# A change to a kernel

A Trainium2 kernel in raw Bass. Each change is traced through the code before it is run; then its result is given, and at the end why.

## The inputs

From the reference program:

~~~python
D_MODEL = 1024
BATCH = 1
SEQ = 512
DEPTH = 2
D_MIX = D_MODEL
W_CONV = D_MIX // 4
W_GLA = D_MIX // 4
W_MLA = D_MIX // 4
W_CFM = D_MIX // 4
SC_WIDTH = 3
GLA_HEADS = 4
GLA_DV = W_GLA // GLA_HEADS
GLA_DK = GLA_DV // 2
GLA_LOWRANK = 16
GLA_TAU = 16.0
GLA_CHUNK = 64
MLA_HEADS = 4
MLA_V_DIM = W_MLA // MLA_HEADS
MLA_NOPE = 64
MLA_ROPE = 32
MLA_Q_RANK = 256
MLA_KV_RANK = 128
ROPE_BASE = 10000.0
Q_BLOCK = 128
CFM_WIDTH = 31
D_FF = 2816
FFN_CONV_WIDTH = 3
DN_ALPHA = (2.0 * DEPTH) ** 0.25
DN_BETA = (8.0 * DEPTH) ** -0.25
EPS = 1e-5
SPLIT_SIZES = (
    W_CONV, W_CONV, W_CONV,
    GLA_HEADS * GLA_DK, GLA_HEADS * GLA_DK, W_GLA, W_GLA,
    GLA_LOWRANK, GLA_LOWRANK,
    MLA_Q_RANK, MLA_KV_RANK, MLA_ROPE,
    2 * W_CFM,
)
D_IN = sum(SPLIT_SIZES)
CHUNK = 64
N_MEM = 256
ROPE_THETA = 10000.0
LN_EPS = 1e-5
POOL_GROUPS = 4
POOL_GROUP_DIM = 128
POOL_WINDOWS = (2, 4, 8, 16)
POOL_WIDTH = POOL_GROUPS * POOL_GROUP_DIM
ATT_HEADS = 8
ATT_HEAD_DIM = 64
def setup_inputs(seed=0):
    out = dict(first_inputs(seed))
    for name, value in second_inputs(seed + 1).items():
        if name != "x":
            out[name + "_2"] = value
    return out
def setup_inputs(seed=0):
    import zlib
    import numpy as np
    out = dict(_drawn_inputs(seed))
    spreads = {}
    factors = {'b_gla_a': 5.862,
     'g_gla_head': 10.802,
     'g_mla_q': 5.06,
     'g_cfm_ln': 16.157,
     'b_cfm_ln': 11.242,
     'b_in_2': 6.198,
     'pool_scale_2': 8.989}
    for name, (base, spread) in spreads.items():
        noise = np.random.default_rng([zlib.crc32(name.encode()), seed]).standard_normal(out[name].shape)
        drawn = base * np.exp(spread * noise) if base else spread * noise
        out[name] = __import__('jax').numpy.asarray(drawn.astype(out[name].dtype))
    for name, factor in factors.items():
        out[name] = (out[name] * factor).astype(out[name].dtype)
    return out
~~~

## The kernel

This version passes the check below. Parts that the changes do not touch are left out, as marked.

~~~python
from contextlib import ExitStack
import concourse.bass as bass
from concourse import mybir
P = 128
S = 512
NT = S // P
D = 1024
KC = D // P
L = 2
F32 = mybir.dt.float32
F32R = mybir.dt.float32r
I32 = mybir.dt.int32
# ... lines 13 to 16 left out
ADD, SUB, MUL, MAX, MIN = ALU.add, ALU.subtract, ALU.mult, ALU.max, ALU.min
# ... lines 18 to 21 left out
W = 256
# ... lines 23 to 27 left out
MH, NOPE, ROPE, MD = 4, 64, 32, 96
R0 = NOPE
MLA_SCALE = MD ** -0.5
# ... lines 31 to 35 left out
K_ID, K_SWA, K_SWB, K_TRF, K_TRB, K_HEAD, K_BLK, K_FREQ, K_CNT, K_REV, K_TOK, K_BNO, K_END = (
# ... lines 37 to 40 left out
def shape_constants():
# ... lines 42 to 45 left out
    for r in range(ROPE):
        c[R0 + (r ^ 16), K_SWA + R0 + r] = 1.0
# ... lines 48 to 52 left out
    c[:, K_BLK:K_BLK + W] = (s // GK) == (np.arange(W)[None, :] // GVD)
# ... lines 54 to 68 left out
COUNTS = {
# ... lines 70 to 95 left out
    "ga_mm": (0, 2, 0),
    "kd_tr": (0, 2, 0),
    "gla_scores": (0, 8, 0),
# ... lines 99 to 108 stand in the diff
    "at_tr": (0, 16, 32),
    "at_out": (0, 16, 32),
    "tok_tr": (0, 4, 4),
# ... lines 112 to 134 left out
    "head_ev": (0, 4, 0),
    "k_cp": (0, 7, 0),
# ... lines 137 to 176 left out
    "head_rope": (0, 5, 13),
    "v_ev": (0, 2, 0),
# ... lines 179 to 220 left out
    def __init__(self, name, sem, step=1):
        self.name, self.sem, self.step = name, sem, step
# ... lines 223 to 225 left out
    def at(self, lane, k):
        layer_is = self.counts[lane.block]
        if lane.block == 2 and self.paced:
            layer_is -= self.paced * TURN_MAX
            k = lane.past * self.paced + k
        return lane.layer * (layer_is * self.step) + (self.first[lane.block] + k) * self.step
    def up(self, lane):
        lane.raised[self] = lane.raised.get(self, 0) + 1
        return self.step
    def last(self, lane, back=0):
        k = lane.raised[self] - back
        if lane.turn is not None:
            k = lane.turn[1] * TURNS.get(lane.turn[0], {}).get(self.name, 0) + k
        return self.at(lane, k)
class Lane:
    def __init__(self, eng, began):
        self.eng, self.began = eng, began
        self.enter(0, 0)
    def enter(self, block, layer):
        self.block, self.layer, self.raised, self.turn = block, layer, {}, None
# ... lines 246 to 250 left out
        self.turn, self.begun = (name, reg), dict(self.raised)
    def loop_end(self, count):
        name, _ = self.turn
        for s in list(self.raised):
# ... lines 255 to 257 left out
            self.raised[s] = self.begun.get(s, 0) + got * count
        self.turn = None
# ... lines 260 to 266 left out
class Stream:
# ... lines 268 to 278 left out
    def hold(self, block, first, after, buffers):
        count = len(buffers) // 2
        for q in range(count):
            self.homes[block, first + q] = buffers[2 * q], buffers[2 * q + 1]
            self.early[block, first + q] = first + q - SPLIT - after[q]
        if first + count < self.PER[block]:
            following = [(block, first + count), (block, first + count + 1)]
        else:
            following = [(1, 0), (1, 1), (2, 0), (2, 1)]
        for unit in following:
            self.early[unit] = count
    def pair(self, block, j, turn=0):
        slot = self.hi[j % SPLIT], self.lo[j % SPLIT]
        return self.homes.get((block, j), slot) if isinstance(turn, int) and turn == 0 else slot
    def free(self, lane, j, turn=0, size=RAW):
        early = self.early.get((lane.block, j), 0) if isinstance(turn, int) and turn == 0 else 0
        return self.number(lane, j, turn, size) + 1 + HELD - early
    def number(self, lane, j, turn=0, size=RAW):
# ... lines 297 to 304 left out
    def load(self, sp, j, parts, turn=0, size=RAW):
        assert len(parts) == 2
        sp.eng.wait_ge(self.split, sp.alone(self.number(sp, j, turn, size) + 1))
        for dst, src in parts:
            sp.eng.dma_start(dst, src).then_inc(self.loaded[j % RAW], 16)
    def part(self, pool, j, turn=0, size=RAW, width=1024):
# ... lines 311 to 318 left out
    def high(self, act, j, turn=0, size=RAW, width=1024):
# ... lines 320 to 324 left out
    def low(self, pool, j, turn=0, size=RAW, width=1024):
# ... lines 326 to 329 left out
    def weights(self, pe, j, turn=0, size=RAW):
        pe.eng.wait_ge(self.split, self.split_is(pe, j, turn, size))
        return self.hi[j % SPLIT], self.lo[j % SPLIT]
    def hi_is(self, pe, j, turn=0, size=RAW):
        return self.number(pe, j, turn, size) + 1
    def split_is(self, pe, j, turn=0, size=RAW):
        return self.number(pe, j, turn, size) + 1 + RAW
    def products(self, lane, j, turn=0, size=RAW):
        return self.number(lane, j, turn, size) + 1 + SPLIT + HELD
class Feed:
# ... lines 340 to 357 left out
    def load(self, sp, n, src):
        dst = self.raw[n % self.RAW]
# ... lines 360 to 362 left out
        sp.eng.dma_start(dst, src).then_inc(self.loaded[n % self.RAW // 2], 16)
# ... lines 364 to 385 left out
def flat(ap):
    return ap.rearrange("p a b -> p (a b)")
def over(ap, shape):
    return ap.broadcast_to(shape)
def build(nc, t, out):
    ctx = ExitStack()
    with ctx:
        def sb(name, shape, dt=F32, to=ctx):
            return to.enter_context(nc.sbuf_tensor(name, shape, dt))
        def sem(name):
            return ctx.enter_context(nc.semaphore(name))
        def signal(name, step=1):
            return Signal(name, sem(name), step)
# ... lines 399 to 403 left out
        konst = sb("konst", [P, K_END])
        gb = sb("gb", [P, 2, D])
        cosA, sinA = sb("cosA", [P, S]), sb("sinA", [P, S])
# ... lines 407 to 419 left out
        ident = konst[:, K_ID:K_ID + P]
        bank = [ctx.enter_context(nc.psum_tensor(f"bank{i}", [P, S], F32)) for i in range(8)]
        one = ExitStack()
        s1 = lambda name, shape, dt=F32: sb(name, shape, dt, one)
        proj = s1("proj", [P, 10, S])
# ... lines 425 to 427 left out
        kh = s1("kh", [P, 4, S])
# ... lines 429 to 433 left out
        gvgg = s1("gvgg", [P, NT, S])
        prow = s1("prow", [96, P])
        prow2 = s1("prow2", [66, 2, P])
        ghead = s1("ghead", [P, W])
        og = s1("og", [P, NT, W])
        gst = s1("gst", [P, 3 * 16])
        over_c = ExitStack()
        pm = [sb(f"pm{i}", [P, S], F32, over_c) for i in range(2)]
        pT = [sb(f"pT{i}", [P, NT, P], F32, over_c) for i in range(2)]
        og2 = sb("og2", [P, NT, W], F32, over_c)
        over_c.close()
        c_hi, c_lo = s1("c_hi", [P, 3, S], F32R), s1("c_lo", [P, 3, S], F32R)
# ... lines 446 to 456 left out
        state, stnew = s1("state", [P, W]), s1("stnew", [P, W])
# ... lines 458 to 460 left out
        vml = s1("vml", [P, NT, W])
        msum, mmx, mrs = s1("msum", [P, 16]), s1("mmx", [P, 16]), s1("mrs", [P, 16])
        one.close()
        qh = gb[:, :, :].rearrange("p a (b n) -> p (a b) n", n=S)
        kdT = proj[:, 6:8, :].rearrange("p a (c n) -> p (a c) n", n=P)
        ya = [proj[:, 1, :], proj[:, 4, :]]
        spare = flat(glu[:])[:, 0:NT * W]
# ... lines 468 to 472 left out
        ld, ld_x = signal("ld_start", 16), signal("ld_x", 16)
        v_step, a_step = signal("v_step"), signal("a_step")
        set_up = signal("set_up")
        tab_arg, tab_sin, tab_mm, tab_ev = signal("tab_arg"), signal("tab_sin"), signal("tab_mm"), signal("tab_ev")
        gb_ld = signal("gb_ld", 16)
        norm_var, norm_sd, norm_z = signal("norm_var"), signal("norm_sd"), signal("norm_z")
        tile_sum = signal("tile_sum")
        norm_tr, norm_hi, norm_lo = signal("norm_tr"), signal("norm_hi"), signal("norm_lo")
        par_ld = signal("par_ld", 16)
        par_tr, par_col = signal("par_tr"), signal("par_col")
        proj_ev = signal("proj_ev")
        ga_mm, la_part, la_x, gexp = signal("ga_mm"), signal("la_part"), signal("la_x"), signal("gexp")
        gv_ev = signal("gv_ev")
        rms_in, rms_sq, rms_mm, rms_rs = signal("rms_in"), signal("rms_sq"), signal("rms_mm"), signal("rms_rs")
        y_val, y_hi, y_lo = signal("y_val"), signal("y_hi"), signal("y_lo")
        cfm_mm, cfm_ln, c_done = signal("cfm_mm"), signal("cfm_ln"), signal("cfm_conv")
        kd_val, kd_tr, kd_ev = signal("kd_val"), signal("kd_tr"), signal("kd_ev")
        g_q, g_s, g_m, g_o, g_st, g_state, g_oev = (signal(n) for n in (
            "gla_q", "gla_scores", "gla_masked", "gla_out", "gla_kv", "gla_state", "gla_out_read"))
# ... lines 492 to 499 stand in the diff
            "up_ev", "up_conv", "up_silu", "up_val", "up_hi", "up_lo"))
        y_zero = signal("y_zero", 16)
        stored, began = sem("stored"), sem("began")
        block = ctx.enter_context(nc.Block())
        def norm_v(V, n, last_unit, summed=None):
# ... lines 505 to 519 left out
            def variance(i):
                V.eng.wait_ge(v_step.sem, V.alone(v_step.last(V)))
                V.eng.bn_aggr(mv[:, i, :], flat(stats[:, i, :, :])).then_inc(norm_var.sem, norm_var.up(V))
# ... lines 523 to 573 left out
        def norm_a(A, n, held=True, rows_scaled=None):
# ... lines 575 to 635 left out
        def chunk(T, units, j, out_bank, cols=slice(0, P), turn=0, size=RAW, kc=KC, n=S, src=None, between=None):
            wh, wl = (w[j % SPLIT][:, 0:kc * P].rearrange("p (k c) -> p k c", c=P) for w in (units.hi, units.lo))
            xh, xl = src or ([xT_hi[:, k, :] for k in range(kc)], [xT_lo[:, k, :] for k in range(kc)])
# ... lines 639 to 651 left out
        SLOT = {c: k if k < 10 else k - 10 for k, c in enumerate(ORDER)}
# ... lines 653 to 659 left out
        B_SC, B_TR, B_AV, B_GS, B_GKV, B_GO = 2, 3, 4, 5, 6, 7
        KD_STEP, GLA_STEP = 5, 6
        FILL1 = [4, 4, 4, 4, 3, 3] + [4, 4, 3] * 4
# ... lines 663 to 668 stand in the diff
        DOWN_HOMES = [flat(x[:, 2 * q:2 * q + 2, :]) for q in range(HELD) for x in (g_hi, g_lo)]
        ring.hold(1, U_OUT + 4, [U_OUT - 1] * 3 + [U_OUT], OUT_HOMES)
        ring.hold(1, U_DOWN + FC - HELD, [U_DOWN + 2 * HELD - 1] * HELD, DOWN_HOMES)
# ... lines 672 to 675 left out
        def loads1(E):
# ... lines 677 to 680 left out
            for j in range(U_OUT):
# ... lines 682 to 691 left out
                elif j == U_UKV:
                    dst = ring.raw[j % RAW]
                    parts = [(dst[:, x:x + W], ukv[:, x:x + W]) for x in (0, W)]
# ... lines 695 to 705 left out
        def rows_unit(E, first, count, w, l, order=None):
            w = w[bass.ds(l, 1)].rearrange("o (k p) n -> (o p) k n", p=P)
            for k in range(count):
# ... lines 709 to 724 left out
        def rows_products(T, tile, first, count, held, x_hi, x_lo, late=None, order=None, ready=None):
            def passes(k, i, hi, lo):
# ... lines 727 to 729 left out
                for x in range(2):
# ... lines 731 to 734 left out
                    if lo:
                        last = T.eng.matmul(o, x_hi[row][:, c], wl[:, n], start=False, stop=k == count - 1)
# ... lines 737 to 748 left out
            for k in range(SPLIT if late else 0, count - held):
# ... lines 750 to 758 left out
            for i in range(NT):
                for k in range(count - held, count):
# ... lines 761 to 776 left out
        def tok_t(T, n, src):
            T.eng.wait_ge(tok_y.sem, tok_y.at(T, n + 1))
            for x in range(2):
                for i in range(NT):
                    last = T.eng.transpose(bank[2 + x][:, i * P:i * P + P], src[:, i, x * P:x * P + P], ident)
                last.then_inc(tok_tr.sem, tok_tr.up(T))
        def tensor1(T):
            pe = T.eng
            begun_units(T, LAST, 0)
            def projected(k):
                o, j = bank[CHUNK_BANK[k]][:], U_OF[k]
                wh, wl = (w[j % SPLIT][:].rearrange("p (k c) -> p k c", c=P) for w in (ring.hi, ring.lo))
                if k == 7:
                    T.eng.wait_ge(v_ev.sem, v_ev.at(T, 1))
# ... lines 791 to 806 left out
                    if kk % 4 == 3:
                        yield
            def values(j):
# ... lines 810 to 816 stand in the diff
                        k, c, n = 2 * j + kk, slice(i * P, i * P + P), slice(kk * S, kk * S + S)
                        last = triple(pe, bank[GV_BANK[i]][:], xT_hi[:, k, c], xT_lo[:, k, c], wh[:, n], wl[:, n], k == 0, k == 7)
                        if kk == 1 and i == NT - 1:
# ... lines 820 to 849 left out
            def gla_scores(n):
# ... lines 851 to 856 left out
                pe.matmul(bank[B_GS][:], eqk[:, d, 1, c * P:c * P + P], flat(qbd[:]), start=True, stop=True).then_inc(g_s.sem, g_s.up(T))
                if n % 4 != 3:
                    pe.matmul(bank[B_GKV][:, 0:W], kdT[:, 4 * d + c, :], gvgg[:, c, 0:W], start=True, stop=True).then_inc(g_st.sem, g_st.up(T))
            def gla_output(n):
# ... lines 861 to 865 left out
                pe.matmul(bank[B_GO][:, 0:W], qikd[:, d, 0, c * P:c * P + P], state[:], start=True, stop=False)
                for hh in range(GH):
                    v = slice(hh * GVD, hh * GVD + GVD)
                    last = pe.matmul(bank[B_GO][:, v], sT[:, hh, :], gvgg[:, c, v], start=False, stop=hh == GH - 1)
# ... lines 870 to 880 left out
            for d in range(2):
                pe.matmul(bank[4 + d][:], gaup[:, d, :], proj[0:32, GA, :], start=True, stop=True).then_inc(ga_mm.sem, ga_mm.up(T))
# ... lines 883 to 887 left out
            T.eng.wait_ge(par_col.sem, par_col.at(T, 1))
            for hh in range(MH):
                for k in range(2):
# ... lines 891 to 921 stand in the diff
                    m = n - 1
                    T.eng.wait_ge(at_p.sem, at_p.at(T, m + 1))
                    if m >= 1:
                        T.eng.wait_ge(at_te.sem, at_te.at(T, m))
                    for k in range(NT):
                        last = pe.transpose(bank[B_TR][:, k * P:k * P + P], pm[m % 2][:, k * P:k * P + P], ident)
                    last.then_inc(at_t.sem, at_t.up(T))
                if n < 16:
# ... lines 930 to 935 stand in the diff
                if n > 1:
                    m = n - 2
                    i, hh = m // 4, m % 4
                    T.eng.wait_ge(at_te.sem, at_te.at(T, m + 1))
                    if hh == 0 and i:
                        T.eng.wait_ge(m_or.sem, m_or.at(T, i))
                    for k in range(NT):
                        last = pe.matmul(bank[B_AV][:, hh * NOPE:hh * NOPE + NOPE], pT[m % 2][:, k, :],
                                         vml[:, k, hh * NOPE:hh * NOPE + NOPE], start=k == 0, stop=k == NT - 1)
# ... lines 945 to 959 left out
            def rows_ready(k):
                s, count = ((tok_lo, 2), (tok_lo, 4), (y_lo, 2), (y_lo, 4))[k // 2]
                T.eng.wait_ge(s.sem, s.at(T, count))
# ... lines 963 to 981 left out
        def squares_a(A, srcs):
            for i, src in enumerate(srcs):
                A.eng.activation(sq[:, i, :], src, ACT.Square).then_inc(rms_sq.sem, rms_sq.up(A))
        def rstd_a(A, r, b, scale=1.0):
# ... lines 986 to 991 left out
        def gain_a(A, first, dst, src):
            for i in range(2):
                A.eng.wait_ge(y_val.sem, y_val.at(A, first + i + 1))
                A.eng.activation(xT_hi[:, dst + i, :], src[i], ACT.Copy, scale=col(G_BR + dst + i)).then_inc(y_hi.sem, y_hi.up(A))
        def tok_sd_a(A, k, cnt, scale):
            A.eng.wait_ge(tok_ms.sem, tok_ms.at(A, k))
            A.eng.activation(gst[:, 16:16 + cnt], gst[:, 0:cnt], ACT.Sqrt, bias=eps, scale=scale).then_inc(tok_sd.sem, tok_sd.up(A))
        def tok_hi_a(A, n, dst):
            for x in range(2):
                A.eng.wait_ge(tok_tr.sem, tok_tr.at(A, 2 * n + x + 1))
                A.eng.activation(xT_hi[:, dst + x, :], bank[2 + x][:], ACT.Copy, scale=col(G_BR + dst + x)).then_inc(tok_hi.sem, tok_hi.up(A))
        def scalar1(A):
# ... lines 1004 to 1016 left out
            act.dma_start(ghead[:], over(t["g_gla_head"][bass.ds(l, 1), :], [P, W])).then_inc(par_ld.sem, par_ld.up(A))
# ... lines 1018 to 1021 left out
                    A.eng.wait_ge(ring.done, ring.products(A, j))
            def evicted(k):
# ... lines 1024 to 1029 stand in the diff
            A.eng.wait_ge(ring.hi_made, A.alone(ring.hi_is(A, SPLIT - 1)))
            evicted(0)
            evicted(1)
            A.eng.wait_ge(proj_ev.sem, proj_ev.last(A))
            squares_a(A, [proj[:, CQ + i, :] for i in range(2)])
            evicted(2)
            evicted(3)
            rstd_a(A, 0, 2)
            squares_a(A, [proj[:, CKV, :]])
            evicted(4)
# ... lines 1040 to 1045 stand in the diff
                act.activation(lax[:, d, :], bank[4 + d][:], ACT.Identity, bias=col(B_GA + d)).then_inc(a_step.sem, a_step.up(A))
                act.activation(qikd[:, d, 0, :], bank[4 + d][:], ACT.Abs, bias=col(B_GA + d)).then_inc(la_part.sem, la_part.up(A))
            evicted(5)
            c_high(2)
# ... lines 1050 to 1055 stand in the diff
                act.activation(qikd[:, d, 0, :], qikd[:, d, 0, :], ACT.Exp, scale=-1.0).then_inc(a_step.sem, a_step.up(A))
            A.eng.wait_ge(a_step.sem, a_step.last(A))
            for d in range(2):
                act.activation(qikd[:, d, 0, :], qikd[:, d, 0, :], ACT.Ln, bias=unit1).then_inc(la_part.sem, la_part.up(A))
            unit_done(U_UKV)
            for x in range(2):
# ... lines 1062 to 1071 stand in the diff
                    at, k = at + BEGUN[k][2], k + 1
                return k
            def beside(n):
# ... lines 1075 to 1087 left out
                if n == 16:
                    tok_sd_a(A, 1, 16, 1.0 / GVD)
            pieces = ended = 0
            for n in range(17):
                if n:
# ... lines 1093 to 1095 left out
                    act.activation(flat(pT[(n - 1) % 2][:]), bank[B_TR][:], ACT.Copy).then_inc(at_te.sem, at_te.up(A))
                if n < 16:
# ... lines 1098 to 1100 left out
                    act.activation(pm[n % 2][:], bank[B_SC][:], ACT.Exp, bias=mmx[:, n:n + 1], scale=MLA_SCALE,
                                          accum_out=msum[:, n:n + 1]).then_inc(at_p.sem, at_p.up(A))
                pieces += FILL1[n]
                for what, k, _ in BEGUN[ended:begun_by(pieces)]:
                    if what == "chunk":
                        evicted(k)
                    elif what == "gv":
                        unit_done(U_GV + k)
                        if k == 3:
                            for i in range(NT):
                                act.activation(gvgg[:, i, 0:W], bank[GV_BANK[i]][:, 0:W], ACT.Copy).then_inc(gv_ev.sem, gv_ev.up(A))
                                act.activation(gvgg[:, i, W:S], bank[GV_BANK[i]][:, W:S], ACT.Silu).then_inc(gv_ev.sem, gv_ev.up(A))
                ended = begun_by(pieces)
                beside(n)
            rstd_a(A, 2, 1)
# ... lines 1116 to 1121 stand in the diff
            for i in range(2):
                A.eng.wait_ge(cfm_ln.sem, cfm_ln.at(A, i + 1))
# ... lines 1124 to 1133 stand in the diff
            rstd_a(A, 4, 0)
            tok_hi_a(A, 1, 4)
            gain_a(A, 0, 6, [u[:, i, :] for i in range(2)])
# ... lines 1137 to 1156 left out
        def tap_of(i, s, tap):
            first = W_UP + 22 * (s % 2) + s // 2 + tap * 44
            return flat(pcol[:, first:].rearrange("p (n a) -> p n a", a=1)[:, bass.ds(i * 2, 1), :])
        def gain_v(V, first, dst, src):
            for i in range(2):
                V.eng.wait_ge(y_hi.sem, y_hi.at(V, first + i + 1))
                V.eng.scalar_tensor_tensor(xT_lo[:, dst + i, :], src[i], col(G_BR + dst + i),
                                                  xT_hi[:, dst + i, :].bitcast(F32), MUL, SUB).then_inc(y_lo.sem, y_lo.up(V))
        def tok_ms_v(V, w, src):
            V.eng.tensor_tensor(spare, flat(src[:]), flat(src[:]), MUL).then_inc(v_step.sem, v_step.up(V))
            V.eng.wait_ge(v_step.sem, v_step.last(V))
            V.eng.tensor_reduce(gst[:, 0:NT * W // w], spare.rearrange("p (g n) -> p g n", n=w), AX.X, ADD).then_inc(tok_ms.sem, tok_ms.up(V))
            V.eng.wait_ge(tok_ms.sem, tok_ms.last(V))
        def tok_y_v(V, k, src):
# ... lines 1171 to 1173 left out
            V.eng.tensor_tensor(src[:], src[:], over(gst[:, 32:36].unsqueeze(2), [P, NT, W]), MUL).then_inc(tok_y.sem, tok_y.up(V))
# ... lines 1175 to 1180 left out
        def vector1(V):
# ... lines 1182 to 1189 left out
            def short_conv(i):
                c, hh, b = (proj[:, SLOT[x + i], :] for x in (6, 8, 4))
                V.eng.wait_ge(proj_ev.sem, proj_ev.at(V, POS[4 + i] + 1))
                v.tensor_tensor(scp[:, i, 1:S + 1], c, hh, MUL).then_inc(v_step.sem, v_step.up(V))
# ... lines 1194 to 1203 left out
            def conformer(count):
                for _ in range(min(count, len(taps))):
                    tap, i = taps.pop(0)
                    w = col(W_CF + 2 * tap + i)
                    if tap == 0:
                        V.eng.wait_ge(proj_ev.sem, proj_ev.at(V, POS[2 * i + 1] + 1))
                        v.tensor_tensor(glu[:, i, HALO:HALO + S], proj[:, SLOT[2 * i], :], proj[:, SLOT[2 * i + 1], :], MUL).then_inc(v_step.sem, v_step.up(V))
                        V.eng.wait_ge(v_step.sem, v_step.last(V))
                        v.tensor_scalar(u[:, i, :], glu[:, i, 0:S], w, None, MUL).then_inc(v_step.sem, v_step.up(V))
                        V.eng.wait_ge(v_step.sem, v_step.last(V))
                    else:
                        raised = v_step if taps else c_done
                        v.scalar_tensor_tensor(u[:, i, :], glu[:, i, tap:tap + S], w, u[:, i, :], MUL, ADD).then_inc(raised.sem, raised.up(V))
                        V.eng.wait_ge(raised.sem, raised.last(V))
            V.eng.wait_ge(rms_rs.sem, rms_rs.at(V, 1))
            for i in range(2):
                v.scalar_tensor_tensor(proj[:, CQ + i, :], proj[:, CQ + i, :], col(G_Q + i), rstd[:, 0, :], MUL, MUL).then_inc(c_val.sem, c_val.up(V))
                V.eng.wait_ge(c_val.sem, c_val.last(V))
            for i in range(3):
                if i == 2:
                    V.eng.wait_ge(rms_rs.sem, rms_rs.at(V, 2))
                    v.scalar_tensor_tensor(proj[:, CKV, :], proj[:, CKV, :], col(G_KV), rstd[:, 1, :], MUL, MUL).then_inc(c_val.sem, c_val.up(V))
# ... lines 1226 to 1242 stand in the diff
                V.eng.wait_ge(v_step.sem, v_step.last(V))
                for c in range(NT):
                    cs = slice(c * P, c * P + P)
# ... lines 1246 to 1263 left out
            def gla_inputs():
                V.eng.wait_ge(gexp.sem, gexp.at(V, 5))
                for d in range(2):
                    qt, kt, qi, kd = eqk[:, d, 0, :], eqk[:, d, 1, :], qikd[:, d, 0, :], qikd[:, d, 1, :]
                    v.scalar_tensor_tensor(qt, proj[:, SLOT[10], :], GK ** -0.5, qt, MUL, MUL).then_inc(v_step.sem, v_step.up(V))
                    V.eng.wait_ge(v_step.sem, v_step.last(V))
                    v.tensor_tensor(kt, proj[:, SLOT[11], :], kt, MUL).then_inc(v_step.sem, v_step.up(V))
# ... lines 1271 to 1277 left out
            head = konst[:, K_HEAD:K_HEAD + GH].unsqueeze(2)
# ... lines 1279 to 1281 left out
            def gla_read(n):
                d, c = n // 4, n % 4 if n < 4 else 7 - n
                V.eng.wait_ge(g_o.sem, g_o.at(V, n + 1))
                if n < 4:
                    v.tensor_copy(og[:, c, :], bank[B_GO][:, 0:W]).then_inc(g_oev.sem, g_oev.up(V))
                else:
                    v.tensor_tensor(og[:, c, :], og[:, c, :], bank[B_GO][:, 0:W], ADD).then_inc(g_oev.sem, g_oev.up(V))
# ... lines 1289 to 1295 left out
            def gla_mask(n):
                d = n // 4
                if n % 4 != 3:
                    V.eng.wait_ge(g_st.sem, g_st.at(V, n + 1 if n < 4 else n))
                    v.tensor_tensor(stnew[:], bank[B_GKV][:, 0:W], konst[:, K_BLK:K_BLK + W], MUL).then_inc(v_step.sem, v_step.up(V))
                    V.eng.wait_ge(v_step.sem, v_step.last(V))
                V.eng.wait_ge(g_s.sem, g_s.at(V, n + 1))
                tri = konst[:, K_TRF + P * d:K_TRF + P * d + P].unsqueeze(1)
# ... lines 1304 to 1306 left out
            def gla_heads():
                og16 = flat(og[:]).rearrange("p (g n) -> p g n", n=GVD)
# ... lines 1309 to 1313 left out
                v.tensor_tensor(og[:], og[:], over(ghead[:].unsqueeze(1), [P, NT, W]), MUL).then_inc(v_step.sem, v_step.up(V))
                V.eng.wait_ge(v_step.sem, v_step.last(V))
                v.tensor_tensor(og[:], og[:], gvgg[:, :, W:S], MUL).then_inc(v_step.sem, v_step.up(V))
                V.eng.wait_ge(v_step.sem, v_step.last(V))
                tok_ms_v(V, W, og)
            def attended(i):
# ... lines 1320 to 1322 left out
                v.tensor_tensor(og2[:, i, :].rearrange("p (g n) -> p g n", g=MH), bank[B_AV][:, 0:W].rearrange("p (g n) -> p g n", g=MH),
                                over(mrs[:, 4 * i:4 * i + 4].unsqueeze(2), [P, MH, NOPE]), MUL).then_inc(m_or.sem, m_or.up(V))
            for n in range(18):
# ... lines 1326 to 1338 left out
                if n < len(TAPS_AT):
                    conformer(TAPS_AT[n])
# ... lines 1341 to 1359 left out
            tok_ms_v(V, W, og2)
# ... lines 1361 to 1405 left out
        AH, HD, MHD, NM = 8, 64, 128, 256
# ... lines 1407 to 1419 left out
        up = s5("up", [P, 4, S])
# ... lines 1421 to 1445 left out
        feed = Feed(sem, [wt[:, i, :] for i in range(Feed.RAW)],
                    *([w[:, i, :] for i in range(2)] + [flat(x[:, 4 + 2 * i:6 + 2 * i, :]) for i in range(2)]
# ... lines 1448 to 1470 left out
        work = [flat(mk[:, x:x + 2, :]) for x in (0, 2)]
# ... lines 1472 to 1478 left out
        ikd, turned = cosA, [sinA[:], *work]
        sg = [cosA, sinA]
# ... lines 1481 to 1483 left out
        mem_tr, mem_hi, mem_lo, iw_fm, iw_tr, iw_ev, mk_ev, mv_ev, pool_hi, pool_lo = (signal(n) for n in (
            "mem_tr", "mem_hi", "mem_lo", "iw_fm", "iw_tr", "iw_ev", "mk_ev", "mv_ev", "pool_hi", "pool_lo"))
        ix_s, ix_rel, ix_use, a_sc, a_or, a_ot, a_oh, a_ol = (signal(n) for n in (
            "ix_s", "ix_rel", "ix_use", "a_sc", "a_or", "a_ot", "a_oh", "a_ol"))
        m_s, m_mx, m_p, m_t, m_te, m_o = (signal(n) for n in ("m_s", "m_mx", "m_p", "m_t", "m_te", "m_o"))
        gt_sig, gt_use, mg_hi, mg_lo, rt_sc, rt_oh, rt_mm, rt_dest, be_ok, slot_oh = (signal(n) for n in (
            "gt_sig", "gt_use", "mg_hi", "mg_lo", "rt_sc", "rt_oh", "rt_mm", "rt_dest", "be_ok", "slot_oh"))
        x_tr, x_hi, x_lo, act_h, h_val, h_tr, h_hi, h_lo, y_ev, yg_use = (signal(n) for n in (
            "x_tr", "x_hi", "x_lo", "act_h", "h_val", "h_tr", "h_hi", "h_lo", "y_ev", "yg_use"))
# ... lines 1493 to 1499 stand in the diff
        OUT2_HOMES = [flat(x[:, c:c + 2, :]) for x, c in ((d_lo, 0), (d_lo, 2), (bm_lo, 0), (bm_lo, 2), (b_lo, 0), (b_lo, 2), (b_hi, 8), (b_hi, 10))]
        ring.hold(2, U2_OUT + 4, [U2_OUT - 1] * 4, OUT2_HOMES)
        def loads2(E):
# ... lines 1503 to 1507 left out
            def pairs(j0, src, c0):
                for j in range(4):
                    dst = ring.raw[(j0 + j) % RAW][:, :].rearrange("p (k n) -> p k n", k=2)
                    ring.load(E, j0 + j, [(dst[:, k:k + 1, :], src[:, 2 * j + k:2 * j + k + 1, c0:c0 + S]) for k in range(2)])
# ... lines 1512 to 1537 left out
            def expert_load(n):
                w, e, k = Feed.UNITS[n]
                if w < 2:
                    src = t[("w1_2", "w3_2")[w]][bass.ds(l, 1), e, :, :].rearrange("o (p k) n -> (o p) k n", p=P)[:, 2 * k:2 * k + 2, :]
                else:
                    src = t["w2_2"][bass.ds(l, 1), e, :, :].rearrange("o (k p) n -> (o p) k n", p=P)[:, k, :]
                feed.load(E, n, src)
# ... lines 1545 to 1558 left out
            with sp.Fori(0, NOV) as bb:
                E.loop("sp_moe", bb)
                with E.eng.If(bb < E.turns):
# ... lines 1562 to 1565 left out
                    for i in range(6):
                        if i < 4:
                            src = (w1, w3)[i // 2][bass.ds(le, 1), :, 4 * (i % 2):4 * (i % 2) + 4, :].rearrange("o p k n -> (o p) k n")
                            dst = wt[:, 2 * i:2 * i + 2, :].rearrange("p a (k n) -> p (a k) n", n=S)
                        else:
                            src = w2[bass.ds(le, 1), :, 2 * (i % 2):2 * (i % 2) + 2, :].rearrange("o p k n -> (o p) k n")
                            dst = wt[:, 2 * i:2 * i + 2, :]
                        sp.dma_start(dst, src).then_inc(ov_wt.sem, ov_wt.up(E))
# ... lines 1574 to 1641 left out
        def tensor2(T):
# ... lines 1643 to 1657 left out
            def index_scores():
                n = next(scored)
                i, c = 1 + n // AH, n % AH // 2
                if n == 0:
                    T.eng.wait_ge(head_rope.sem, head_rope.at(T, 5))
# ... lines 1663 to 1707 left out
            for j in range(4):
                if j >= 2:
                    T.eng.wait_ge(mk_ev.sem, mk_ev.at(T, j - 1))
                chunk(T, ring, U2_MK + j, bank[4 + j % 2], n=NM, src=tuple([m[:, k, :] for k in range(KC)] for m in (memT_hi, memT_lo)))
# ... lines 1712 to 1764 left out
            for n in range(18):
                if n < 16:
                    i, hh = n // 4, n % 4
                    if n >= 2:
                        T.eng.wait_ge(m_p.sem, m_p.at(T, n - 1))
                    pe.matmul(bank[2 + n % 2][:, 0:NM], mq[:, hh, i * P:i * P + P], mk[:, hh, :], start=True, stop=True).then_inc(m_s.sem, m_s.up(T))
# ... lines 1771 to 1778 left out
                if n > 1:
                    m = n - 2
                    i, hh = m // 4, m % 4
                    T.eng.wait_ge(m_te.sem, m_te.at(T, m + 1))
                    if hh == 0 and i >= 2:
                        T.eng.wait_ge(m_or.sem, m_or.at(T, i - 1))
                    for k in range(2):
                        last = pe.matmul(bank[6 + i % 2][:, hh * P:hh * P + P], mem_pT[m % 2][:, k * P:k * P + P],
                                         mvv[:, k, hh * P:hh * P + P], start=k == 0, stop=k == 1)
# ... lines 1788 to 1797 left out
            T.eng.wait_ge(head_rope.sem, head_rope.at(T, ROPED))
# ... lines 1799 to 1850 left out
            pe.matmul(bank[1][:, 0:NT * NE], konst[:, K_TRF:K_TRF + P], flat(oh[:, 2, :, :]), start=True, stop=True)
            pe.matmul(bank[1][:, NT * NE:2 * NT * NE], ones[:], flat(oh[:, 2, :, :]), start=True, stop=True).then_inc(rt_mm.sem, rt_mm.up(T))
# ... lines 1853 to 1856 left out
            def rows_turned(src):
                src = src[:].rearrange("p (c k) -> p k c", k=KC)
# ... lines 1859 to 1921 left out
            with pe.Fori(0, NOV) as bb:
                T.loop("t_moe", bb)
                with T.eng.If(bb < T.turns):
# ... lines 1925 to 1929 left out
                    for w in range(2):
                        for k in range(KC):
                            src = wt[:, 4 * w + k // 2, (k % 2) * S:(k % 2) * S + S]
# ... lines 1933 to 1950 left out
        def scalar2(A):
# ... lines 1952 to 1977 left out
            for c in range(21):
# ... lines 1979 to 1985 left out
                if c < ROPED:
                    A.eng.wait_ge(proj_ev.sem, A.alone(proj_ev.last(A)))
                    if c >= len(turned):
                        A.eng.wait_ge(head_rope.sem, head_rope.at(A, c - len(turned) + 1))
                    there = turn_ld[c % len(turned)]
                    for q in range(0, P, 32):
                        act.dma_start(turned[c % len(turned)][q:q + 32, :], pdest[c][q ^ 32:(q ^ 32) + 32, :]).then_inc(there.sem, there.up(A))
# ... lines 1993 to 2050 left out
            for u in range(NT * PAIRS + 3):
# ... lines 2052 to 2059 left out
                if 0 < u <= NT * PAIRS:
                    for k in (2 * u - 2, 2 * u - 1):
# ... lines 2062 to 2065 left out
                        act.activation(flat(apT[k % 2])[:, 0:nk], bank[4 + k % 2][:, 0:nk], ACT.Copy).then_inc(at_te.sem, at_te.up(A))
# ... lines 2067 to 2085 left out
            act.dma_start(row128[:], t["konst"][:, K_END:K_END + P]).then_inc(rb_ld.sem, rb_ld.up(A))
# ... lines 2087 to 2092 left out
            def hidden_high(e):
                A.eng.wait_ge(h_tr.sem, h_tr.at(A, e + 1))
                act.activation(flat(hT_hi[:]), bank[4][:], ACT.Copy).then_inc(h_hi.sem, h_hi.up(A))
# ... lines 2096 to 2123 left out
            with act.Fori(0, NOV) as bb:
                A.loop("a_moe", bb)
                with A.eng.If(bb < A.turns):
# ... lines 2127 to 2132 left out
                    act.activation(flat(ov_hT[:]), bank[4][:], ACT.Copy).then_inc(ov_read.sem, ov_read.up(A))
# ... lines 2134 to 2140 left out
        def vector2(V):
# ... lines 2142 to 2150 left out
            def rope(r):
                x = ikd[:] if r == 0 else iq[:, r - 1, :] if r < 5 else qk[:, r - 1, :] if r < 9 else qk[:, r - 9, :]
                y = turned[r % len(turned)]
                there = turn_ld[r % len(turned)]
                V.eng.wait_ge(there.sem, V.alone(there.at(V, 4 * (r // len(turned)) + 4)))
# ... lines 2156 to 2158 left out
                v.tensor_tensor(x, x, y, ADD).then_inc(head_rope.sem, head_rope.up(V))
                if r + 1 < ROPED:
                    V.eng.wait_ge(head_rope.sem, V.alone(head_rope.last(V)) if r in (8, 10) else head_rope.last(V))
            def pool(g4):
# ... lines 2163 to 2173 left out
                v.tensor_tensor(cur[:, 0:16], cur[:, 0:16], konst[:, K_CNT + 16 * g4:K_CNT + 16 * g4 + 16], MUL).then_inc(v_step.sem, v_step.up(V))
# ... lines 2175 to 2178 left out
            def accumulate():
                n = next(scored)
                i, hh = 1 + n // AH, n % AH
# ... lines 2182 to 2205 left out
            v.tensor_scalar(flat(iwc), bank[7][:, 0:NT * AH], AH ** -0.5, None, MUL).then_inc(iw_ev.sem, iw_ev.up(V))
# ... lines 2207 to 2316 left out
            v.tensor_copy(flat(rsc[:]), bank[2][:, 0:NT * NE]).then_inc(v_step.sem, v_step.up(V))
# ... lines 2318 to 2336 left out
            def first_best(hot, src, n):
                v.tensor_reduce(rbest[:, :, 0:1], src, AX.X, MAX).then_inc(v_step.sem, v_step.up(V))
                V.eng.wait_ge(v_step.sem, v_step.last(V))
                v.tensor_tensor(hot, src, over(rbest[:, :, 0:1], [P, NT, n]), ALU.is_equal).then_inc(v_step.sem, v_step.up(V))
                V.eng.wait_ge(v_step.sem, v_step.last(V))
                v.tensor_tensor(hot, hot, over(konst[:, K_REV:K_REV + n].unsqueeze(1), [P, NT, n]), MUL).then_inc(v_step.sem, v_step.up(V))
# ... lines 2343 to 2407 left out
            for a in range(2):
                v.tensor_tensor(slot_b[:, NT * a:NT * a + NT, :], slot_b[:, NT * a:NT * a + NT, :],
                                       over(konst[:, K_TOK:K_TOK + NT].unsqueeze(2), [P, NT, NB + 1]), MUL).then_inc(v_step.sem, v_step.up(V))
# ... lines 2411 to 2431 left out
            v.tensor_tensor(bcmp[:], over(pend[:].unsqueeze(1), [P, NOV, NE]),
                                   over(konst[:, K_BNO:K_BNO + NOV].unsqueeze(2), [P, NOV, NE]), ALU.is_le).then_inc(v_step.sem, v_step.up(V))
# ... lines 2434 to 2442 left out
            def hidden_low(e):
                V.eng.wait_ge(h_hi.sem, h_hi.at(V, e + 1))
                v.tensor_tensor(flat(hT_lo[:]), bank[4][:], flat(hT_hi[:]).bitcast(F32), SUB).then_inc(h_lo.sem, h_lo.up(V))
# ... lines 2446 to 2492 left out
        def loads0(E):
# ... lines 2494 to 2497 left out
            sp.dma_start(konst[:], t["konst"][:, 0:K_END]).then_inc(ld.sem, ld.up(E))
            sp.dma_start(proj[0:N_ANGLES, 3, :], t["konst"][0:N_ANGLES, K_TURN:N_KONST]).then_inc(ld.sem, ld.up(E))
            for i in range(NT):
                sp.dma_start(h[:, i, :], x_rows[:, i, :]).then_inc(ld_x.sem, ld_x.up(E))
        def gpsimd0(G):
# ... lines 2503 to 2506 left out
            g.memset(mean_of[:], 1.0 / W).then_inc(set_up.sem, set_up.up(G))
# ... lines 2508 to 2516 left out
        def tensor0(T):
# ... lines 2518 to 2522 left out
            for n in range(4):
                T.eng.matmul(bank[4 + n][:], proj[0:N_ANGLES, 3, n * P:n * P + P], proj[0:N_ANGLES, 4, :], start=True, stop=True).then_inc(tab_mm.sem, tab_mm.up(T))
# ... lines 2525 to 2527 left out
        def scalar0(A):
# ... lines 2529 to 2531 left out
            A.eng.activation(proj[0:N_ANGLES, 4, :], proj[0:N_ANGLES, 5, :], ACT.Sin).then_inc(tab_sin.sem, tab_sin.up(A))
# ... lines 2533 to 2536 left out
        def vector0(V):
# ... lines 2538 to 2543 left out
            v.tensor_copy(ang, proj[0:N_ANGLES, 0, :].bitcast(I32)).then_inc(v_step.sem, v_step.up(V))
# ... lines 2545 to 2616 left out
~~~

## The check

Each version is built for the chip and then run in the instruction-level simulator with its race detector on. The run must end, and the outputs must be finite and agree with the reference within bounds. A version can fail by a data race, a semaphore race, a deadlock, NaN or inf, wrong values, a read of memory that it has not written, or a refusal by the build. The simulator fills memory that was never written with NaN and refuses most reads of bytes that still belong to an earlier tile.

## Change 1, to the kernel above

~~~diff
--- before.py
+++ after.py
@@ -99,10 +99,9 @@
     "gla_kv": (0, 6, 0),
     "gla_out": (0, 8, 0),
     "rms_mm": (0, 5, 0),
-    "head_sw": (0, 5, 0),
-    "turn_ld0": (0, 0, 20),
-    "turn_ld1": (0, 0, 16),
-    "turn_ld2": (0, 0, 16),
+    "turn_ld0": (0, 2, 20),
+    "turn_ld1": (0, 4, 16),
+    "turn_ld2": (0, 4, 16),
     "at_scores": (0, 16, 16),
     "cfm_mm": (0, 1, 0),
     "cfm_conv": (0, 1, 0),
@@ -492,8 +491,8 @@
         tok_ms, tok_sd, tok_y, tok_tr, tok_hi, tok_lo = (signal(n) for n in (
             "tok_ms", "tok_sd", "tok_y", "tok_tr", "tok_hi", "tok_lo"))
         c_val, c_h, c_l = signal("c_val"), signal("c_h"), signal("c_l")
-        head_ev, head_sw, head_rope, k_cp, v_ev = (signal(n) for n in (
-            "head_ev", "head_sw", "head_rope", "k_cp", "v_ev"))
+        head_ev, head_rope, k_cp, v_ev = (signal(n) for n in ("head_ev", "head_rope", "k_cp", "v_ev"))
+        turn_ld = [signal(f"turn_ld{n}", 16) for n in range(3)]
         at_s, at_mx, at_p, at_t, at_te, at_o, m_or = (signal(n) for n in (
             "at_scores", "at_max", "at_p", "at_tr", "at_pT", "at_out", "m_or"))
         up_ev, up_cv, up_act, up_val, up_hi, up_lo = (signal(n) for n in (
@@ -663,6 +662,7 @@
         BEGUN = [("gv", j, 4) for j in range(4)] + [("chunk", k, 6) for k in range(8, 14)] + [("mean", 0, 1), ("chunk", 14, 6), ("var", 0, 1), ("chunk", 15, 6)]
         TAPS0 = 8
         TAPS_AT = [4, 2, 4, 4, 4, 5, 0, 0, 7, 6, 6, 6, 6]
+        turned_q = [pm[0][:], pm[1][:], flat(pT[0][:]), flat(pT[1][:])]
         GA, KR, CQ, CKV = SLOT[12], SLOT[12], SLOT[13], SLOT[15]
         Q_G, B_GA, G_Q, G_KV, W_CF, G_CF, B_CF, G_BR, W_UP = 0, 6, 8, 10, 11, 73, 75, 77, 85
         OUT_HOMES = [x[:] for x in out_gla + out_k + out_v]
@@ -810,7 +810,6 @@
                 wh, wl = ring.weights(T, U_GV + j)
                 if j == 0:
                     T.eng.wait_ge(v_ev.sem, v_ev.at(T, 2))
-                    T.eng.wait_ge(head_rope.sem, head_rope.at(T, 5))
                     T.eng.wait_ge(k_cp.sem, k_cp.at(T, 4))
                 for kk in range(2):
                     for i in range(NT):
@@ -891,31 +890,21 @@
                     n = slice(hh * MD, hh * MD + MD)
                     last = triple(pe, bank[HEAD_BANK[hh]][0:MD, :], wh[:, k, n], wl[:, k, n], c_hi[:, k, :], c_lo[:, k, :], k == 0, k == 1)
             last.then_inc(ring.done, 1)
-            def swap(r):
-                if r >= 2:
-                    T.eng.wait_ge(head_rope.sem, head_rope.at(T, r - 1))
-                src = qh[0:MD, r, :] if r < MH else proj[0:MD, KR, :]
-                pe.matmul(bank[4 + r % 2][0:MD, :], konst[0:MD, K_SWA:K_SWA + MD], src, start=True, stop=True).then_inc(head_sw.sem, head_sw.up(T))
             whole(6)
             T.eng.wait_ge(head_ev.sem, head_ev.at(T, MH))
             T.eng.wait_ge(la_part.sem, la_part.at(T, 2))
-            swap(0)
-            swap(1)
             T.eng.wait_ge(c_l.sem, c_l.at(T, 3))
             wh, wl = ring.weights(T, U_UKV)
             for hh in range(MH):
                 n = slice(hh * P, hh * P + P)
                 triple(pe, bank[HEAD_BANK[hh]][:], wh[:, n], wl[:, n], c_hi[:, 2, :], c_lo[:, 2, :], True, True)
-            swap(2)
             wh, wl = (w[:, 0:S].rearrange("p (h n) -> p h n", h=MH)[:, :, NOPE:P] for w in (wh, wl))
             T.eng.wait_ge(proj_ev.sem, proj_ev.at(T, 7))
             for i in range(NT):
                 c = slice(i * P, i * P + P)
                 last = triple(pe, bank[1 - i // 2][:, (i % 2) * W:(i % 2) * W + W], c_hi[:, 2, c], c_lo[:, 2, c], wh, wl, True, True)
             last.then_inc(ring.done, 1)
-            swap(3)
             whole(7)
-            swap(4)
             dense = dense_work()
             for n in range(18):
                 if 0 < n < 17:
@@ -930,6 +919,8 @@
                     i, hh = n // 4, n % 4
                     if n == 0:
                         T.eng.wait_ge(k_cp.sem, k_cp.at(T, 7))
+                    if i == 0:
+                        T.eng.wait_ge(head_rope.sem, head_rope.at(T, hh + 2))
                     pe.matmul(bank[B_SC][:], qh[0:MD, hh, i * P:i * P + P], kh[0:MD, hh, :], start=True, stop=True).then_inc(at_s.sem, at_s.up(T))
                 for _ in range(FILL1[n]):
                     next(dense)
@@ -1024,6 +1015,10 @@
                 unit_done(U_OF[k])
                 c = ORDER[k]
                 act.activation(proj[:, SLOT[c], :], bank[CHUNK_BANK[k]][:], ACT.Sigmoid if c in (1, 3) else ACT.Copy).then_inc(proj_ev.sem, proj_ev.up(A))
+            def halves_turned(there, dst, src):
+                for x in range(2):
+                    to, of = R0 + 16 * x, R0 + 16 - 16 * x
+                    act.dma_start(dst[to:to + 16, :], src[of:of + 16, :]).then_inc(there.sem, there.up(A))
             def c_high(i):
                 A.eng.wait_ge(c_val.sem, c_val.at(A, i + 1))
                 act.activation(c_hi[:, i, :], proj[:, CQ + i, :], ACT.Copy).then_inc(c_h.sem, c_h.up(A))
@@ -1040,6 +1035,7 @@
             c_high(0)
             c_high(1)
             rstd_a(A, 1, 3, scale=2.0)
+            halves_turned(turn_ld[0], u[:, 1, :], proj[:, KR, :])
             A.eng.wait_ge(par_col.sem, par_col.at(A, 1))
             for d in range(2):
                 A.eng.wait_ge(ga_mm.sem, ga_mm.at(A, d + 1))
@@ -1050,6 +1046,9 @@
             unit_done(U_UQ)
             for hh in range(MH):
                 act.activation(qh[0:MD, hh, :], bank[HEAD_BANK[hh]][0:MD, :], ACT.Copy).then_inc(head_ev.sem, head_ev.up(A))
+            A.eng.wait_ge(head_ev.sem, head_ev.last(A))
+            for hh in range(MH):
+                halves_turned(turn_ld[1 + hh // 2], turned_q[hh], qh[:, hh, :])
             evicted(6)
             A.eng.wait_ge(la_part.sem, la_part.last(A))
             for d in range(2):
@@ -1062,10 +1061,10 @@
                 act.activation(vml[:, 2 * x:2 * x + 2, :], bank[1 - x][:].rearrange("p (i n) -> p i n", i=2), ACT.Copy).then_inc(v_ev.sem, v_ev.up(A))
             for hh in range(MH):
                 act.activation(kh[0:NOPE, hh, :], bank[HEAD_BANK[hh]][0:NOPE, :], ACT.Copy).then_inc(k_cp.sem, k_cp.up(A))
-            evicted(7)
-            A.eng.wait_ge(head_rope.sem, head_rope.at(A, 5))
+            A.eng.wait_ge(head_rope.sem, head_rope.at(A, 1))
             for hh in range(1, MH):
                 act.activation(kh[R0:MD, hh, :], kh[R0:MD, 0, :], ACT.Copy).then_inc(k_cp.sem, k_cp.up(A))
+            evicted(7)
             def begun_by(pieces):
                 at, k = 0, 0
                 while k < len(BEGUN) and at + BEGUN[k][2] <= pieces:
@@ -1116,6 +1115,7 @@
             for what, k, _ in BEGUN[ended:]:
                 if what == "chunk":
                     evicted(k)
+            tok_sd_a(A, 2, 4, 1.0 / W)
             load_gb(A, t["ln1_g"][bass.ds(l, 1), :], t["ln1_b"][bass.ds(l, 1), :])
             for j in range(U_OUT, U_OUT + SPLIT):
                 ring.high(A, j)
@@ -1124,10 +1124,9 @@
                 act.activation(u[:, i, :], u[:, i, :], ACT.Silu, bias=col(B_CF + i)).then_inc(a_step.sem, a_step.up(A))
             A.eng.wait_ge(a_step.sem, a_step.last(A))
             squares_a(A, [u[:, i, :] for i in range(2)])
-            tok_sd_a(A, 2, 4, 1.0 / W)
+            tok_hi_a(A, 0, 2)
             tok_sd_a(A, 3, 4, 1.0 / W)
             rstd_a(A, 3, 1)
-            tok_hi_a(A, 0, 2)
             A.eng.wait_ge(rms_in.sem, rms_in.at(A, 2))
             A.eng.wait_ge(rms_mm.sem, rms_mm.at(A, 4))
             squares_a(A, ya)
@@ -1226,17 +1225,17 @@
                     V.eng.wait_ge(c_val.sem, c_val.last(V))
                 V.eng.wait_ge(c_h.sem, c_h.at(V, i + 1))
                 v.tensor_tensor(c_lo[:, i, :], proj[:, CQ + i, :], c_hi[:, i, :].bitcast(F32), SUB).then_inc(c_l.sem, c_l.up(V))
-            conformer(TAPS0)
-            turn = u[R0:MD, 1, :]
-            for hh in range(MH + 1):
-                r = qh[R0:MD, hh, :] if hh < MH else proj[R0:MD, KR, :]
-                o = r if hh < MH else kh[R0:MD, 0, :]
-                V.eng.wait_ge(head_sw.sem, head_sw.at(V, hh + 1))
-                v.tensor_tensor(turn, bank[4 + hh % 2][R0:MD, :], sinA[R0:MD, :], MUL).then_inc(v_step.sem, v_step.up(V))
+            def turn(there, count, o, r, y):
+                V.eng.wait_ge(there.sem, there.at(V, count))
+                v.tensor_tensor(y, y, sinA[R0:MD, :], MUL).then_inc(v_step.sem, v_step.up(V))
                 v.tensor_tensor(r, r, cosA[R0:MD, :], MUL).then_inc(v_step.sem, v_step.up(V))
                 V.eng.wait_ge(v_step.sem, v_step.last(V))
-                v.tensor_tensor(o, r, turn, ADD).then_inc(head_rope.sem, head_rope.up(V))
+                v.tensor_tensor(o, r, y, ADD).then_inc(head_rope.sem, head_rope.up(V))
                 V.eng.wait_ge(head_rope.sem, head_rope.last(V))
+            turn(turn_ld[0], 2, kh[R0:MD, 0, :], proj[R0:MD, KR, :], u[R0:MD, 1, :])
+            conformer(TAPS0)
+            for hh in range(MH):
+                turn(turn_ld[1 + hh // 2], 4, qh[R0:MD, hh, :], qh[R0:MD, hh, :], turned_q[hh][R0:MD, :])
             V.eng.wait_ge(la_part.sem, la_part.at(V, 4))
             for d in range(2):
                 v.scalar_tensor_tensor(lax[:, d, :], lax[:, d, :], 0.0, qikd[:, d, 0, :], MIN, SUB).then_inc(v_step.sem, v_step.up(V))
@@ -1493,7 +1492,6 @@
         ov_begin, ov_products, ov_read, ov_val = (signal(n) for n in ("ov_begin", "ov_products", "ov_read", "ov_val"))
         ov_wt, ov_x, ov_st = (signal(n, 16) for n in ("ov_wt", "ov_x", "ov_st"))
         h_st, rb_ld = (signal(n, 16) for n in ("h_st", "rb_ld"))
-        turn_ld = [signal(f"turn_ld{n}", 16) for n in range(3)]
         PAR2 = 9
         xb_ld, y_st, y_last, yg_sc = signal("xb_ld", 16), signal("y_st", 16), signal("y_last", 16), signal("yg_sc")
         ygl = [signal(f"yg_ld{i}", 16) for i in range(NT)]
~~~

### Trace

1. The diff, hunk by hunk.
 - COUNTS: `head_sw` goes; `turn_ld0/1/2` get 2, 4, 4 raises in block 1.
 - Signals: `head_sw` goes; `turn_ld` is created earlier, with step 16, and its later creation is removed.
 - `turned_q = [pm[0], pm[1], pT[0], pT[1]]` is new.
 - `values`: the wait `head_rope` 5 goes.
 - tensor1: `swap(0..4)` (banks 4 and 5) goes; the first four scores wait for `head_rope` 2..5.
 - scalar1: `halves_turned` issues DMAs on the ACT queue, from `proj[:, KR, :]` to `u[:, 1, :]` and from `qh` to `turned_q`. The `kh` copies wait for `head_rope` 1 and precede `evicted(7)`.
 - scalar1 tail: `tok_sd_a(A, 2, ...)` and `tok_hi_a(A, 0, 2)` move earlier.
 - vector1: `turn` replaces the PSUM swap reads; the key turn comes before `conformer(TAPS0)`.

2. DMA counts. One `halves_turned` call makes two DMAs, each +16. The key call gives `turn_ld[0]` 2 raises, and `turn(turn_ld[0], 2, ...)` waits for 2. Heads 0 and 1 give `turn_ld[1]` 4 raises, heads 2 and 3 give `turn_ld[2]` 4. Both heads of a pair wait for 4, the full count. These match COUNTS 2, 4, 4, so `at` stays consistent with block 2's 20, 16, 16. These full counts mean that all the data landed.

3. Row mapping. For x=0, to=64 and of=80; for x=1, to=80 and of=64. The old matrix had `R0 + (r ^ 16)` to `R0 + r`, the same exchange of 16 rows. The Vector operands all start at partition 64, in one quadrant. The DMA stays within SBUF and makes no cast. Values and operands are legal.

4. Does the key DMA read `proj[:, KR, :]` before its eviction completes? Its issue follows c_high(0), c_high(1), whose `c_val` waits rest on `rms_rs` 1, raised after `evicted(3)`. The place of chunk 12 in `ORDER` and the body of `rstd_a` are left out, so this cannot be settled from the printed lines. No verdict rests on it. The destination `u[:, 1, :]` is next written on Vector by `turn`'s own product, after its wait for the load, and then by tap 0 for i=1, after `turn` has waited for its own sum.

5. Order of the query sources. Scalar raises `head_ev` four times, waits for `head_ev.last(A)`, then issues DMAs from `qh`. Vector rotates `qh[R0:MD, hh, :]` only after 4 raises for the pair, so the in-place product cannot overtake the DMA read. That direction closes.

6. Who owns the destinations `turned_q`? The allocations read `pm` (2 × 2048 bytes per partition), `pT` (2 × 4·128·4 = 4096 bytes), `og2` (4·256·4 = 4096 bytes), then `over_c.close()`, then `c_hi, c_lo = s1("c_hi", [P, 3, S], F32R), s1("c_lo", ...)`. With X the base:
 - pm[0] X+0..2047, pm[1] X+2048..4095, pT[0] X+4096..6143, pT[1] X+6144..8191, og2 X+8192..12287.
 - c_hi 6144 bytes: c_hi[:,0] on pm[0], c_hi[:,1] on pm[1], c_hi[:,2] on pT[0].
 - c_lo: c_lo[:,0] on pT[1], c_lo[:,1:3] on og2.
 The closed stack exists to give this overlay; both groups total 12288 bytes.

7. Heads 0, 1 and 3. Their targets are c_hi[:,0], c_hi[:,1] and c_lo[:,0]. Their last readers are the query products with `c_hi[:, k, :], c_lo[:, k, :]`, k = 0, 1. Scalar's `unit_done(U_UQ)` waits for those products before the head evictions, and the DMAs come after. Vector's `c_lo` subtractions for i = 0, 1 precede the products through `c_l`. These three close.

8. Head 2 targets pT[0], which is c_hi[:,2,:], rows 64..95. When does c_hi[:,2] die? Scalar writes it in `c_high(2)`, before `unit_done(U_UQ)`. Its readers are Vector's i = 2 subtraction, which raises `c_l` 3, and Tensor after `c_l.at(T, 3)`: `triple(pe, bank[HEAD_BANK[hh]][:], wh[:, n], wl[:, n], c_hi[:, 2, :], c_lo[:, 2, :], ...)` for four heads, then the value products with `c_hi[:, 2, c]` for four token tiles. All use the full 128 partitions.

9. Is there a wait before that DMA for those readers? The printed sequence is: `unit_done(U_UQ)`, four `head_ev` copies, wait `head_ev.last(A)`, DMAs for hh = 0..3, `evicted(6)`, later `unit_done(U_UKV)`. The wait that would cover the key and value products stands after the DMAs. Tensor starts those products only after `head_ev` MH, the very event that releases the DMA, and after `whole(6)`. Nothing makes Tensor wait for `turn_ld` there, nor the DMA for Tensor. So the writes to c_hi[64:96, 2, :] and the reads of eight groups of products are unordered; Vector's subtraction has no wait printed between it and the DMA either. If the DMA lands first, rotated query rows replace the compressed key-value rows.

10. Removed waits. Dropping `head_rope` 5 in `values` goes with dropping the swap banks 4 and 5; no `head_sw` reader remains there. Scores for i = 0 wait for `head_rope` hh + 2: 2, 3, 4, 5, matching key first, then queries 0..3. Later i reuse rotated heads.

11. Reuse of pm by attention. `pm[0]` is written by Exp for n = 0 after the scores that waited for `head_rope` 2, so turn 0 has read it. `pm[1]` follows `head_rope` 3. pT[0] is first written after the transpose of n = 0, where no explicit `head_rope` 4 is evident before it: Vector's maxima follow all four turns in Vector's program, and Exp needs the maximum. This closes.

12. Moved copies and tail. `kh` copies wait for `head_rope` 1, which needs only the key DMA and Vector's early work, so no cycle appears. For `tok_hi_a(A, 0, 2)` moved ahead of `tok_sd_a(A, 3, ...)`, the Tensor order around it is left out; no fault is shown.

13. Weighing. The overlay of pT[0] on c_hi[:,2] is fixed by the allocation lines, and the missing order holds on every schedule. A race detector would meet it before any output comparison. The key source in step 4 is only uncertain. The forecast is a data race between head 2's turning DMA and the uses of `c_hi[:, 2, :]`; wrong values would be the later symptom.

Verdict before the run: it fails with a data race (chance of passing: 7 in 100).

### Result

The version read memory that it had not written, or went out of bounds.

~~~text
RuntimeError: Attempt to read data for sbuf tensor c_hi (id: 54) accessed memory that's potentially conflicting with
  - pT0 (line 393, 
~~~

## Trying a fix

Step 9 found it: the message's reader c_hi (id 54) is `c_hi[:, 2, :]`, and pT0 is head 2's `turned_q` target; line 393 likely is `sb`'s return, where the message is cut. Head 2 needs dead bytes: by step 6, `og2[:, 0:2, :]` covers only `c_lo[:, 1, :]`.

~~~diff
--- before.py
+++ after.py
@@ -663,5 +663,5 @@
         TAPS0 = 8
         TAPS_AT = [4, 2, 4, 4, 4, 5, 0, 0, 7, 6, 6, 6, 6]
-        turned_q = [pm[0][:], pm[1][:], flat(pT[0][:]), flat(pT[1][:])]
+        turned_q = [pm[0][:], pm[1][:], flat(og2[:, 0:2, :]), flat(pT[1][:])]
         GA, KR, CQ, CKV = SLOT[12], SLOT[12], SLOT[13], SLOT[15]
         Q_G, B_GA, G_Q, G_KV, W_CF, G_CF, B_CF, G_BR, W_UP = 0, 6, 8, 10, 11, 73, 75, 77, 85
~~~

`c_lo[:, 1, :]` was last read by the query products, and `unit_done(U_UQ)` waits for those before the DMAs. `og2` is next written by `attended` on Vector, after Vector's own turns. Shape, counts and space stay the same, and the remaining targets were closed in step 7. The risk left is a fault hidden so far: the key source of step 4, or the reordered tail. Chance of passing: 85 in 100.

The patched version passed the check.

The run bears out step 9: moving head 2's target alone clears the refusal, and no second fault shows in the simulator (the patched version was not run on a chip). The patch cures the fault. It adds no wait, and it keeps the whole change and its overlap with the key and value products. The printed code shows no other target to mend. The reordered tail and the key source of step 4 were not tested alone. The head of `unit_done` and the calls of `attended` are left out, so that `unit_done(U_UQ)` makes its wait, and that nothing else touches `og2` in between, rests on the pass as well as on the printed lines.

## Why change 1 failed

The rule that decides comes from the check: the simulator refuses most reads of bytes that still belong to another tensor, here `pT0`. Before the change, the swap went through PSUM banks 4 and 5. `pT[0]` was first written by attention's copy from `bank[B_TR]`, which Scalar issues after `unit_done(U_UKV)`, so the compressed key-value rows were already dead.

A chip could be harmed: nothing orders the DMA against the reads, and where it lands first, turned query rows replace compressed key-value rows in 32 partitions. The Trainium skill's DMA page leaves ordering to semaphore waits, and none is printed here.

The trace in hindsight. Steps 6, 8 and 9 found the place and the missing order, and the patched version passes with head 2's target alone moved. Step 13 went wrong in the class: "A race detector would meet it before any output comparison." That assumed only the race detector stood before the comparison. The check's own text says that the simulator "refuses most reads of bytes that still belong to an earlier tile", and step 6 had already shown that writer and reader use different tensors on the same bytes. Once the DMA lands before a read of `c_hi[:, 2, :]`, that ownership check fires at the read; the message does not say which reader it was. Step 13 weighed it nowhere.

Step 7 closed heads 0, 1 and 3 soundly: `unit_done(U_UQ)` precedes their DMAs, the printed readers of those slices end there, and the patched version leaves these targets where they were. Step 11 rests on the Vector maxima, whose lines are left out.

To carry over. When scratch moves into tensors that share bytes with others through a closed allocation stack, map each new target to the overlaid slice and check that a wait or an explicit drain puts the new write after that slice's last reader; in this simulator such a fault can be reported as a read of another tensor's bytes and not as a race.
